# A change to a kernel

A Trainium2 kernel in raw Bass. Each change is traced through the code before it is run; then its result is given, and at the end why.

## The inputs

From the reference program:

~~~python
D_MODEL = 1024
BATCH = 1
SEQ = 256
DEPTH = 1
HEAD_DIM = 64
N_MOBA_HEADS = 6
N_DIL_HEADS = 6
N_MEM_HEADS = 4
N_MEM = 256
MOBA_BLOCK = 256
MOBA_TOPK = 3
MOBA_QCHUNK = 128
DIL_PATTERNS = ((128, 1), (512, 4), (2048, 16))
DIL_BLOCK = 128
D_FF = 2816
CONV_WIDTH = 3
ROPE_THETA = 10000.0
EPS = 1e-6
N_BRANCHES = 3
MOBA_W = N_MOBA_HEADS * HEAD_DIM
DIL_W = N_DIL_HEADS * HEAD_DIM
MEM_W = N_MEM_HEADS * HEAD_DIM
IN_COLS = 3 * MOBA_W + 3 * DIL_W + MEM_W + N_BRANCHES * D_MODEL
DEPTH_2 = 2
CHUNK = 64
Q_BLOCK = 128
LN_EPS = 1e-5
DEEPNORM_ALPHA = (2 * DEPTH_2) ** 0.25
DEEPNORM_BETA = (8 * DEPTH_2) ** -0.25
FFN_RES = 0.5
H_A = 8
HD_A = 64
ROT_A = HD_A // 4
ROPE_THETA_2 = 500000.0
A_W = H_A * 2 * HD_A
H_B = 16
P_B = 64
D_INNER = H_B * P_B
G_B = 2
N_B = 128
CONV_B = 4
CONV_DIM = D_INNER + 2 * G_B * N_B
H_C = 16
HD_C = 64
C_W = H_C * HD_C
N_BRANCH = 3
BR_W = 1024
_SEGMENTS = (A_W, A_W, A_W, D_INNER, CONV_DIM, H_B, C_W, C_W, C_W, N_BRANCH * D_MODEL)
def setup_inputs(seed=0):
    out = dict(first_inputs(seed))
    for name, value in second_inputs(seed + 1).items():
        if name != "x":
            out[name + "_2"] = value
    return out
def setup_inputs(seed=0):
    import zlib
    import numpy as np
    out = dict(_drawn_inputs(seed))
    spreads = {}
    factors = {'mix_norm_g': 8.0,
     'mem_norm_g': 8.0,
     'moba_q_norm_g': 8.0,
     'moba_k_norm_g': 8.0,
     'dil_q_norm_g': 8.0,
     'dil_k_norm_g': 8.0,
     'mem_q_norm_g': 8.0,
     'mem_k_norm_g': 8.0,
     'ffn_norm_g': 3.871,
     'ffn_conv_b': 7.688,
     'gate_bias_2': 8.0,
     'diff_lambda_2': 6.242,
     'diff_subln_g_2': 33.284,
     'ssm_conv_b_2': 8.0,
     'ssm_A_log_2': 27.856,
     'ssm_D_2': 29.426,
     'ssm_norm_g_2': 26.473}
    for name, (base, spread) in spreads.items():
        noise = np.random.default_rng([zlib.crc32(name.encode()), seed]).standard_normal(out[name].shape)
        drawn = base * np.exp(spread * noise) if base else spread * noise
        out[name] = jnp.asarray(drawn.astype(out[name].dtype))
    for name, factor in factors.items():
        out[name] = (out[name] * factor).astype(out[name].dtype)
    return out
~~~

## The kernel

This version passes the check below. Parts that the changes do not touch are left out, as marked.

~~~python
from contextlib import ExitStack
import numpy as np
import concourse.bass as bass
from concourse import mybir
ALU = mybir.AluOpType
ACT = mybir.ActivationFunctionType
F32 = mybir.dt.float32
F32R = mybir.dt.float32r
I32 = mybir.dt.int32
AX_X = mybir.AxisListType.X
P = 128
D = 1024
TOK = 256
T = TOK // P
KD = D // P
FF = 2816
KF = FF // P
FFC = KF // 2
HD = 64
BANK = 512
# ... lines 21 to 28 stand in the diff
LN_EPS = 1e-5
SCALE = HD ** -0.5
# ... lines 31 to 39 left out
PAIRS = 8
BRANCH_TILES = (3, 3, 2)
MIX = dict(qa=0, ka=1024, va=2048, zb=3072, xbc=4096, dt=5632, qc=5648, kc=6672, vc=7696, gate=8720)
NH = 16
DH = 8
# ... lines 45 to 61 left out
def constants():
# ... lines 63 to 84 left out
    half = 8
# ... lines 86 to 98 left out
    def __init__(self, name, index, mode, srcs, act, pair, evacs=1):
        self.name, self.index, self.mode, self.srcs, self.act = name, index, mode, srcs, act
        self.pair, self.evacs = pair, evacs
# ... lines 102 to 107 left out
        c.slot0 = self.slot
# ... lines 109 to 121 left out
    return [[(s, i - lag) for s, lag in zip(stages, lags) if 0 <= i - lag < n]
            for i in range(n + max(lags))]
# ... lines 124 to 132 stand in the diff
                while done < len(beats) and done < rate * halves:
                    steps += beats[done]
                    done += 1
        prev = c
    return steps + [("drain", prev)], beats[done:]
def plan_block1(plan):
# ... lines 139 to 143 left out
    beats = [[("pair1", p), ("pair1", p + 1)] for p in range(0, PAIRS, 2)]
    beats += beats_of(2 * PAIRS, ("out1", "turn1", "score1"), (3, 2, 0))
    return head, beats
def plan_layer(plan):
    def a(name, n, pair, evacs=1, w="w_mix_in_2", act="xT"):
        return Chunk(name, n, "A", [(w, h, MIX.get(name, 0) + n * BANK) for h in range(2)], act, pair, evacs)
    def b(name, n, pair, w="w_mix_in_2", act="xT"):
# ... lines 151 to 154 left out
    ffn1 = plan.ffn({"index": 0})
    ffn1["after"] = list(plan.free)
    mix = [plan.chunk(j[0](j[1], j[2], i % 2, *j[3:])) for i, j in enumerate(jobs)]
# ... lines 158 to 164 left out
    ffn2 = plan.ffn({"index": 1})
    return ffn1, mix, out, ffn2
def with_splits(steps, end):
    all_ = []
    for step in steps:
        all_.append(step)
# ... lines 171 to 181 stand in the diff
    beats += [[("snorm", 0), ("snorm", 1)]]
    tail = beats_of(NH, ("osplit", "kout", "ksum", "ksoft", "kscore"), (4, 3, 2, 1, 0))
    tail[1].append(("bsplit", 0))
    tail[1].append(("bsplit", 1))
# ... lines 186 to 192 stand in the diff
    branch = [c for c in mix if c.name == "branch"]
    before(("dout", 2 * DH - 1), ("drain", z[0]))
    before(("drain", z[0]), ("sout", 1))
# ... lines 196 to 202 stand in the diff
    head1, beats1 = plan_block1(plan)
    branch1_slot0 = plan.slot
    plan.slot += 4
    out1 = [plan.chunk(Chunk("out1", n, "A", [("w_out", h, n * BANK) for h in range(2)], "mT", n)) for n in range(2)]
    ffn0 = plan.ffn({"index": None})
    start = (plan.slot, list(plan.free))
    ffn1, mix, out2, ffn2 = plan_layer(plan)
    SLOT_LAP = plan.slot - start[0]
# ... lines 211 to 217 left out
    with ctx:
        def sb(name, shape, dt=F32):
            return ctx.enter_context(nc.sbuf_tensor(name, shape, dt))
        def sem(name):
            return ctx.enter_context(nc.semaphore(name))
# ... lines 223 to 226 left out
        ring, ring_lo = both("ring", [P, SLOTS, SLOT])
        ring_hi = sb("ring_hi", [P, HIGHS, SLOT], F32R)
# ... lines 229 to 249 left out
        oA, xs = qa, ka
# ... lines 251 to 254 left out
        memT = wide[:, 16:24, :]
# ... lines 256 to 266 left out
        small = sb("small", [P, 256])
        cols = sb("cols", [P, 256])
        rows = sb("rows", [P, 2, P])
        bcast = sb("bcast", [P, 4 * HD + 3 * NH])
# ... lines 271 to 274 left out
        act_j = sb("act_j", [P, P])
        pos = sb("pos", [P, T], I32)
        ps = ctx.enter_context(nc.psum_tensor("ps", [P, 8, BANK], F32))
        S0, S1, TB, OB = 4, 5, 6, 7
# ... lines 279 to 281 left out
        ident, ones, after, from_on = (cst(n) for n in ("ident", "ones", "after", "from_on"))
# ... lines 283 to 285 left out
        multiplied, in_loaded, par1_loaded, par_loaded, rows1_loaded = (sem(n) for n in ("multiplied", "in_loaded", "par1_loaded", "par_loaded", "rows1_loaded"))
# ... lines 287 to 292 left out
        prob1_turned, prob1_copied, out1_ready, out1_copied, branch1_free = (sem(n) for n in ("prob1_turned", "prob1_copied", "out1_ready", "out1_copied", "branch1_free"))
        mixed1, q_turned, q_copied, k_turned, k_copied = (sem(n) for n in ("mixed1", "q_turned", "q_copied", "k_turned", "k_copied"))
        d_score, d_masked, d_peak, d_exp, d_w = (sem(n) for n in ("d_score", "d_masked", "d_peak", "d_exp", "d_w"))
        d_turned, d_copied, d_out, d_sq, d_norm = (sem(n) for n in ("d_turned", "d_copied", "d_out", "d_sq", "d_norm"))
        oa_turned, oa_copied, lam_arg, lam_exp, lam_ready = (sem(n) for n in ("oa_turned", "oa_copied", "lam_arg", "lam_exp", "lam_ready"))
        dt_ready, dt_arg, dt_log, dt_done, z_exp = (sem(n) for n in ("dt_ready", "dt_arg", "dt_log", "dt_done", "z_exp"))
        xbc_begun, xbc_exp, xbc_done, xs_turned, xs_copied = (sem(n) for n in ("xbc_begun", "xbc_exp", "xbc_done", "xs_turned", "xs_copied"))
        cb_ready, cb_masked, seg_built, seg_ready, seg_exp = (sem(n) for n in ("cb_ready", "cb_masked", "seg_built", "seg_ready", "seg_exp"))
        l_ready, y_ready, y_gated, y_sq, y_sum = (sem(n) for n in ("l_ready", "y_ready", "y_gated", "y_sq", "y_sum"))
# ... lines 302 to 312 stand in the diff
            return lap(L, k + 1, 6)
        CHAIN_LAP = 2000
        class Chain:
            def __init__(self, eng, s):
                self.eng, self.sem, self.n, self.L = eng, s, 0, None
            def link(self, ins):
                self.n += 1
                ins.then_inc(self.sem, 1)
# ... lines 321 to 328 left out
        def _(sp):
# ... lines 330 to 342 left out
            def load(L, s, src):
                w, half, c0 = src
# ... lines 345 to 395 left out
            with sp.Fori(0, LAYERS) as L:
# ... lines 397 to 402 left out
                at = ROWS2["gate_b"]
                sp.dma_start(rows[at:at + 24, 0, :], ins["gate_bias_2"][bass.ds(L, 1)].rearrange("l r (a b) -> (l r a) b", b=P)).then_inc(rows_loaded, 16)
                at = ROWS2["norm"]
                sp.dma_start(rows[at:at + 8, 0, :], row("ssm_norm_g_2")).then_inc(rows_loaded, 16)
                at = ROWS2["subln"]
# ... lines 408 to 429 left out
        def tiles(b):
            return ps[:, b, :].rearrange("p (f n) -> p f n", n=TOK)
        def wait_drained(eng, L, c):
            for b, n in c.need.items():
# ... lines 434 to 446 stand in the diff
                pe.matmul(out_, stat[0], mov[0], start=first, stop=False)
                pe.matmul(out_, stat[0], mov[1], start=False, stop=False)
                return pe.matmul(out_, stat[1], mov[0], start=False, stop=last)
# ... lines 450 to 476 stand in the diff
                    for j in js:
                        for side in range(2):
                            b = 2 * j + side
                            s = s0 + b
# ... lines 481 to 493 stand in the diff
                if before_down:
                    before_down()
                for b in range(4):
                    pe.wait_ge(drained[b], lap(L, f["free0"][b] + FFC // 2 + (b < 2), FREE_LAP[b]))
# ... lines 498 to 512 stand in the diff
                    for g in range(2):
                        for k in range(4):
# ... lines 515 to 539 left out
            def score1(u):
                p, qt, nk = u // 2, u % 2, keys1(u)
# ... lines 542 to 544 left out
                for m in range(2):
                    r = slice(HD * m, HD * (m + 1))
                    mm = pe.matmul(ps[:, S0 + m, (u % 2) * TOK:(u % 2) * TOK + nk], qT[r, p, qt * P:(qt + 1) * P],
# ... lines 548 to 561 left out
            def out1_of(u):
# ... lines 563 to 569 left out
                for m in range(2):
                    for k in range(nt):
                        v = V_COL[p] + HD * m
                        mm = pe.matmul(ps[HD * m:HD * (m + 1), OB, (u % 4) * P:(u % 4 + 1) * P], tok1[:, k, v:v + HD],
                                       wt[:, u % 2, (m * nt + k) * P:(m * nt + k + 1) * P],
                                       start=(k == 0), stop=(k == nt - 1))
# ... lines 576 to 584 stand in the diff
                    score1(step[1])
                elif step[0] == "turn1":
# ... lines 587 to 590 left out
            for c in head1[-2:]:
                wait_drained(pe, None, c)
            for j in range(4):
# ... lines 594 to 613 stand in the diff
            with pe.Fori(0, LAYERS) as L:
# ... lines 615 to 619 left out
                def dt():
                    pe.wait_ge(par_loaded, lap(L, 5 * 16, 5 * 16))
                    for t in range(T):
                        for k in range(KD):
                            for part in acts["xT"]:
                                mm = pe.matmul(ps[:, OB, t * NH:(t + 1) * NH], part[:, k, t * P:(t + 1) * P].bitcast(F32), dtw[:, k, :],
                                               start=(k == 0 and part is xT_hi), stop=(k == KD - 1 and part is xT_lo))
                    mm.then_inc(dt_ready, 1)
                def turn_qk(j):
# ... lines 629 to 640 left out
                def dscore(u):
                    h, qt = u // 2, u % 2
# ... lines 643 to 647 left out
                    for m in range(2):
                        r = slice(HD * m, HD * (m + 1))
                        mm = pe.matmul(ps[:, S0 + m, (u % 2) * TOK:(u % 2) * TOK + nk], qT[r, h, qt * P:(qt + 1) * P],
                                       kT[r, h, 0:nk], start=True, stop=True)
                    mm.then_inc(d_score, 1)
                def dturn(u):
# ... lines 654 to 662 left out
                def dout(u):
                    h, nt = u // 2, 1 + u % 2
                    pe.wait_ge(d_copied, lap(L, u + 1, 2 * DH))
                    if u == 0:
                        for n in (4, 5):
# ... lines 668 to 681 stand in the diff
                        for t in range(T):
                            tr = pe.transpose(ps[:, TB + j % 2, (2 * h + t) * P:(2 * h + t + 1) * P],
                                              oA[:, t, (2 * j + h) * P:(2 * j + h + 1) * P], ident)
# ... lines 685 to 703 left out
                def cb(g):
# ... lines 705 to 708 left out
                def sdecay(u):
# ... lines 710 to 770 left out
                attention = dict(turn_qk=turn_qk, dscore=dscore, dturn=dturn, dout=dout, turn_oa=turn_oa, turn_xs=turn_xs,
                                 cb=cb, sdecay=sdecay, sout=sout, snorm=snorm, kscore=kscore, ksum=ksum, kout=kout)
# ... lines 773 to 775 left out
                wait_xT(L, 5)
# ... lines 777 to 794 stand in the diff
        @block.scalar
        def _(act):
            chain = Chain(act, act_chain)
            def norm_cols(L, event, g, b, dst, hi):
                for t in range(T):
                    act.wait_ge(hat_turned, lap(L, 4 * event + 2 * t + 1, 12))
                    for k in range(4):
# ... lines 802 to 804 left out
                        elif b is None:
                            ins_ = act.activation(o, i, ACT.Copy, scale=g[:, k:k + 1])
                        else:
                            ins_ = act.activation(o, i, ACT.Identity, scale=g[:, k:k + 1], bias=b[:, k:k + 1])
# ... lines 809 to 819 stand in the diff
            def sigmoid(places, done):
# ... lines 821 to 825 left out
            def squares(src, event):
                for t in range(T):
# ... lines 828 to 831 left out
                    act.activation(wide[:, 4:8, :].rearrange("p a n -> p (a n)"), src[:, t, :], ACT.Square,
                                   accum_out=small[:, 64 + 2 * event + t:65 + 2 * event + t]).then_inc(sq_ready, 1)
# ... lines 834 to 844 stand in the diff
                down_splits(L, f)
            def ffn_conv(f):
                def up(it, js):
                    for j in js:
                        for side in range(2):
                            split(None, f["slot0"] + 2 * j + side + HIGHS, it)
                        act.wait_ge(multiplied, f["slot0"] + 2 * j + 2 + it * 4)
# ... lines 852 to 898 left out
            def score1(u):
                nk, at = keys1(u), (u % 4) * 16
# ... lines 901 to 907 left out
            def turn1(u):
# ... lines 909 to 911 left out
                act.activation(wt[:, u % 2, 0:2 * keys1(u)], ps[:, TB, 0:2 * keys1(u)], ACT.Copy).then_inc(prob1_copied, 1)
            def out1_of(u):
                act.wait_ge(out1_ready, u + 1)
                for place in (o1T, acts["o1T"][0]):
                    ins_ = act.activation(place[:, u // 2, (u % 2) * P:(u % 2 + 1) * P], ps[:, OB, (u % 4) * P:(u % 4 + 1) * P], ACT.Copy)
                ins_.then_inc(out1_copied, 1)
            for step in steps1:
# ... lines 919 to 925 stand in the diff
                    score1(step[1])
                elif step[0] == "turn1":
# ... lines 928 to 930 left out
            for j in range(4):
                split(None, branch1_slot0 + j + HIGHS)
                act.wait_ge(mixed1, j + 1)
                act.activation(xT_hi[:, 2 * j:2 * j + 2, :], mT[:, 2 * j:2 * j + 2, :], ACT.Copy).then_inc(m_hi, 1)
# ... lines 935 to 941 left out
            with act.Fori(0, LAYERS) as L:
# ... lines 943 to 1026 left out
                def turn_qk(j):
# ... lines 1028 to 1032 left out
                def dscore(u):
                    nk, at = P * (1 + u % 2), (u % 4) * 16
# ... lines 1035 to 1041 left out
                def dturn(u):
                    nk = P * (1 + u % 2)
                    act.wait_ge(d_turned, lap(L, u + 1, 2 * DH))
                    if u >= 2:
# ... lines 1046 to 1057 stand in the diff
                        act.wait_ge(lam_ready, lap(L, 1, 1))
                    for place in (qT, kT_r):
                        ins_ = act.activation(place[:, 2 * j:2 * j + 2, :], tiles(TB + j % 2), ACT.Copy, scale=small[:, 166:167])
                    ins_.then_inc(oa_copied, 1)
                def turn_xs(j):
                    act.wait_ge(xs_turned, lap(L, j + 1, 4))
                    act.activation(xs[:, :, 2 * j * P:(2 * j + 2) * P], tiles(TB + j % 2), ACT.Copy).then_inc(xs_copied, 1)
                def sdecay(u):
# ... lines 1066 to 1106 left out
                attention = dict(turn_qk=turn_qk, dscore=dscore, dturn=dturn, dout=dout, turn_oa=turn_oa, turn_xs=turn_xs,
                                 sdecay=sdecay, snorm=snorm, bsplit=bsplit, kscore=kscore, ksum=ksum, kout=kout, drain=drain)
# ... lines 1109 to 1114 left out
                split(L, mix[0].slot0 + 1)
                for step in mixed:
# ... lines 1117 to 1123 stand in the diff
                    split(L, slot)
                act.preload_act_table(ACT.Silu)
# ... lines 1126 to 1131 left out
        def _(dve):
# ... lines 1133 to 1135 left out
            def ask_root(L, ins_):
                ins_.then_inc(root_asked, 1)
                roots[0] += 1
# ... lines 1139 to 1147 stand in the diff
            def hidden_parts(L, f, it, j):
                k = bass.ds(it * 4 + 2 * j, 2)
                dve.tensor_copy(h2_hi[:, k, :], h2[:, k, :]).then_inc(h_hi, 1)
                dve.wait_ge(h_hi, lap(L, f["h0"] + j + 1, 2 * FFC) + it * 2)
                low(h2_lo[:, k, :], h2[:, k, :], h2_hi[:, k, :]).then_inc(h_lo, 1)
# ... lines 1153 to 1178 left out
                    dve.tensor_scalar(xhat[:, t, :], src[:, t, :], r, float(D) ** 0.5, ALU.mult, ALU.mult).then_inc(hat_ready, 1)
            def ffn_mul(L, f):
# ... lines 1181 to 1192 stand in the diff
                    up(it, range(2))
                up(FFC // 2, range(1))
                down_splits(L, f)
            def ffn_conv(f):
                def up(it, js):
                    for j in js:
# ... lines 1199 to 1201 left out
                        for tap in (1, 0):
# ... lines 1203 to 1205 left out
                            for side, dst in enumerate((act_s, conv_s)):
                                for ft in range(2):
                                    tile = it * 4 + (2 * j + ft + side * KF)
                                    o = dst[:, j, ft * TOK + s:(ft + 1) * TOK]
                                    ins_ = dve.scalar_tensor_tensor(
# ... lines 1211 to 1312 left out
            def peak(L, u, nk, per, masked, peak_):
                at = (u % 4) * 16
# ... lines 1315 to 1318 left out
            def score1(u):
                p, qt, nk = u // 2, u % 2, keys1(u)
# ... lines 1321 to 1331 left out
            def turn1(u):
                nk, at = keys1(u), (u % 4) * 16
# ... lines 1334 to 1336 left out
                for m in range(2):
                    e = ex[:, u % 2, m * nk:(m + 1) * nk]
                    ins_ = dve.tensor_scalar(e, e, small[:, at + 4 + m:at + 5 + m], None, ALU.mult)
                ins_.then_inc(prob1, 1)
            for step in steps1:
# ... lines 1342 to 1348 stand in the diff
                    turn1(step[1])
            for p in range(0, PAIRS, 2):
                dve.wait_ge(out1_copied, 2 * p + 4)
                low(acts["o1T"][1][:, p:p + 2, :], o1T[:, p:p + 2, :], acts["o1T"][0][:, p:p + 2, :]).then_inc(o1_split, 1)
            dve.wait_ge(gate_ready, 12)
            for j in range(4):
                b = 4 * (j % 2)
                dve.wait_ge(multiplied, branch1_slot0 + j + 1)
# ... lines 1357 to 1359 left out
                for r in range(3):
                    e = wide[:, 8 * r + 2 * j:8 * r + 2 * j + 2, :].rearrange("p a n -> p (a n)")
                    ins_ = dve.tensor_tensor(parts[r], bank(b + r), e, ALU.mult)
# ... lines 1363 to 1396 left out
            with dve.Fori(0, LAYERS) as L:
# ... lines 1398 to 1424 left out
                def drain(c):
# ... lines 1426 to 1446 left out
                    elif c.name == "xbc":
                        for j in range(2):
                            dve.wait_ge(xbc_begun, lap(L, 2 * c.index + j + 1, 6))
                            for s in (1, 2, 3):
                                for f in range(2):
                                    k = P + (3 - s) * N_XBC + 4 * c.index + 2 * j + f
                                    o = conv_s[:, j, f * TOK + s:(f + 1) * TOK]
                                    ins_ = dve.scalar_tensor_tensor(o, tiles(2 * p + j)[:, f, 0:TOK - s], cols[:, k:k + 1], o, ALU.mult, ALU.add)
# ... lines 1455 to 1471 left out
                    elif c.name == "branch":
# ... lines 1473 to 1475 left out
                        for j in range(2):
# ... lines 1477 to 1481 left out
                            if c.r:
                                dve.wait_ge(drained[b], lap(L, c.need[b] + 1, FREE_LAP[b]))
                                ins_ = dve.tensor_tensor(m, m, conv_s[:, j, :], ALU.add)
# ... lines 1485 to 1494 left out
                def dt():
# ... lines 1496 to 1500 left out
                    dve.tensor_reduce(small[:, 160:162], pr, AX_X, ALU.add).then_inc(lam_arg, 1)
# ... lines 1502 to 1504 left out
                    link(dve.tensor_tensor(small[:, 164:165], small[:, 163:164], small[:, 162:163], ALU.subtract))
                    link(dve.tensor_scalar(small[:, 166:167], cols[:, ROWS2["subln"]:ROWS2["subln"] + 1], small[:, 169:170], None, ALU.mult))
# ... lines 1507 to 1513 stand in the diff
                    link(dve.tensor_tensor(two(0), ps[:, OB, 0:T * NH].rearrange("p (t h) -> p t h", t=T), over_t(bcast[:, 256:272]), ALU.add))
                    sync()
# ... lines 1516 to 1520 left out
                def turn_qk(j):
# ... lines 1522 to 1524 left out
                def dscore(u):
                    qt = u % 2
# ... lines 1527 to 1535 left out
                def dturn(u):
                    nk, at = P * (1 + u % 2), (u % 4) * 16
                    dve.wait_ge(d_exp, lap(L, u + 1, 2 * DH))
# ... lines 1539 to 1541 left out
                    link(dve.reciprocal(small[:, at + 4:at + 6], small[:, at + 2:at + 4]))
                    sync()
                    link(dve.tensor_scalar(e0, e0, small[:, at + 4:at + 5], None, ALU.mult))
# ... lines 1545 to 1556 stand in the diff
                    low(qT_r[:, k, :], qT[:, k, :], kT_r[:, k, :]).then_inc(oa_split, 1)
                def bsplit(g):
                    k = slice(4 * g, 4 * g + 4)
                    dve.wait_ge(ob_hi, lap(L, g + 1, 2))
                    low(zT_lo[:, k, :], zT[:, k, :], xbc_r[:, k, :]).then_inc(ob_split, 1)
# ... lines 1562 to 1566 left out
                def cb(g):
                    dve.wait_ge(cb_ready, lap(L, g + 1, 2))
                    dve.tensor_tensor(cbm[:, g, :], ps[:, S0 + g, 0:CAUS], cst("causal"), ALU.mult).then_inc(cb_masked, 1)
                def sdecay(u):
# ... lines 1571 to 1576 left out
                    for t, r in enumerate((slice(0, TOK), slice(TOK, CAUS))):
                        ins_ = dve.scalar_tensor_tensor(lmat[:, u % 2, r], ex[:, u % 2, r], dts[:, 2, t * NH + u:t * NH + u + 1],
                                                        cbm[:, g, r], ALU.mult, ALU.mult)
                    ins_.then_inc(l_ready, 1)
                def sout(u):
# ... lines 1582 to 1588 stand in the diff
                        dve.tensor_tensor(zT[:, p, :], s, zT[:, p, :], ALU.mult).then_inc(y_gated, 1)
                def snorm(g):
                    dve.wait_ge(y_root, lap(L, g + 1, 2))
                    r = sm[:, g, 0:TOK]
                    for k in range(4 * g, 4 * g + 4):
                        w = cols[:, ROWS2["norm"] + k:ROWS2["norm"] + k + 1]
                        ins_ = dve.scalar_tensor_tensor(zT[:, k, :], zT[:, k, :], w, r, ALU.mult, ALU.mult)
                    ins_.then_inc(o_b, 1)
                def kscore(u):
# ... lines 1598 to 1604 left out
                    dve.scalar_tensor_tensor(z, ps[:, S0 + u % 2, 0:CAUS], SCALE, cst("strict_neg"), ALU.mult, ALU.add).then_inc(s_masked, 1)
                    dve.wait_ge(s_masked, lap(L, u + 1, NH))
                    dve.scalar_tensor_tensor(lmat[:, u % 2, :], z, -1.0, z, ALU.mult, ALU.max).then_inc(s_abs, 1)
                def ksoft(u):
                    dve.wait_ge(s_log, lap(L, u + 1, NH))
                    b = lmat[:, u % 2, :]
                    dve.scalar_tensor_tensor(b, sm[:, u % 2, 0:CAUS], 0.0, b, ALU.max, ALU.add).then_inc(s_soft, 1)
                def ksum(u):
# ... lines 1613 to 1619 stand in the diff
                ffn_mul(L, ffn1)
                turn_rows()
                layer_norm(0, ffn1["slot0"] + 3 * FFC, FFN_RES / ALPHA, ffn1["after"])
                split(L, mix[0].slot0 + 1)
                for step in mixed:
# ... lines 1625 to 1631 stand in the diff
                    split(L, slot)
                layer_norm(1, out2[1].slot0 + 2, 1 / ALPHA, out2[1].after)
                split(L, ffn2["slot0"] + 1)
# ... lines 1635 to 1638 left out
        def _(pool):
# ... lines 1640 to 1654 left out
            def root(L, a):
                roots[0] += 1
                pool.wait_ge(root_asked, lap(L, roots[0], ROOTS_LAP))
                n = a.shape[-1]
                pool.tensor_tensor(a, a, cst("minus_half").to_broadcast([P, n]), ALU.pow).then_inc(root_done, 1)
# ... lines 1660 to 1669 left out
            with pool.Fori(0, LAYERS) as L:
# ... lines 1671 to 1680 left out
                def sdecay(u):
# ... lines 1682 to 1686 left out
                    for n, (m, t) in enumerate(((after, 0), (after, 1), (ones, 1))):
                        ins_ = pool.tensor_tensor(seg_w[:, u % 2, n * P:(n + 1) * P], m,
                                                  dts[:, 4, t * NH + u:t * NH + u + 1].to_broadcast([P, P]), ALU.mult)
                    ins_.then_inc(seg_built, 1)
                residual(0)
# ... lines 1692 to 1700 stand in the diff
            pool.wait_ge(x_ready, x_count(LAYERS, 0))
# ... lines 1702 to 1724 left out
~~~

## The check

Each version is built for the chip and then run in the instruction-level simulator with its race detector on. The run must end, and the outputs must be finite and agree with the reference within bounds. A version can fail by a data race, a semaphore race, a deadlock, NaN or inf, wrong values, a read of memory that it has not written, or a refusal by the build. The simulator fills memory that was never written with NaN and refuses most reads of bytes that still belong to an earlier tile. The race detector takes semaphore waits and drains, with what follows from them, as order. Queue order serves between TensorE's matmuls and transposes, except in the row-tile case below; on another engine it does not order a compute instruction's write after an earlier compute instruction's read, whatever the distance. It also counts as data races, when nothing orders them, two engines on one PSUM bank and 32-partition quadrant, reads included; two matmuls from different row tiles of one tiling mode into one bank and quadrant; and two Pool instructions in which different Q7 cores both read or both write the same 16 partitions, the cores being counted from each operand's start partition. A wait on an engine's compute instruction covers its earlier compute instructions. Most reads of SBUF or PSUM bytes last written under another tensor's name are refused, padding included.

## Change 1, to the kernel above

~~~diff
--- before.py
+++ after.py
@@ -21,8 +21,9 @@
 LAYERS = 2
 SLOTS = 4
 HIGHS = 2
+HALVES = 2
 SLOT = 2048
-RATE1, RATE2 = 2.0, 1.75
+RATE1, RATE2 = 1.0, 0.875
 ALPHA = (2 * LAYERS) ** 0.25
 FFN_RES = 0.5
 RMS_EPS = 1e-6
@@ -124,9 +125,9 @@
 def woven(chunks, beats, first, rate):
     steps, done, halves, prev = [], 0, 0, None
     for n, c in enumerate(chunks):
-        for half in range(2):
-            steps.append(("half", c, half))
-            if half == 0 and prev is not None:
+        for part in range(2 * HALVES):
+            steps.append(("half", c, part // HALVES, part % HALVES))
+            if part == 0 and prev is not None:
                 steps.append(("drain", prev))
             if n >= first:
                 halves += 1
@@ -171,11 +172,12 @@
         if step[0] == "half":
             s = step[1].slot0 + step[2] + HIGHS
             if s < end:
-                all_.append(("split", s))
+                all_.append(("split", s, step[3]))
     return all_
 def mixer_steps(mix):
     beats = [[("turn_qk", 2 * j), ("turn_qk", 2 * j + 1)] for j in range(4)]
     beats += beats_of(2 * DH, ("dout", "dturn", "dscore"), (3, 2, 0))
+    beats += [[("dnorm", 0)]]
     beats += [[("turn_oa", 0), ("turn_oa", 1)], [("turn_oa", 2), ("turn_oa", 3)]]
     beats += [[("turn_xs", 0), ("turn_xs", 1)], [("turn_xs", 2), ("turn_xs", 3)], [("cb", 0), ("cb", 1)]]
     beats += beats_of(NH, ("sout", "sdecay"), (2, 0))
@@ -186,7 +188,7 @@
     beats += tail
     steps, rest = woven(mix, beats, 6, RATE2)
     assert not rest
-    steps.insert(steps.index(("half", mix[6], 0)), ("dt",))
+    steps.insert(steps.index(("half", mix[6], 0, 0)), ("dt",))
     def before(a, b):
         assert steps.index(a) < steps.index(b), (a, b)
     z = [c for c in mix if c.name == "zb"]
@@ -196,7 +198,7 @@
     before(("drain", z[1]), ("sout", NH // 2 + 1))
     before(("sout", NH - 1), ("drain", branch[0]))
     for b, last in ((0, ("turn_oa", 3)), (2, ("bsplit", 1)), (4, ("osplit", NH - 1))):
-        before(last, ("half", branch[b], 0))
+        before(last, ("half", branch[b], 0, 0))
     return steps
 def program(nc, ins, out):
     plan = Plan()
@@ -302,11 +304,11 @@
         o_b, s_score, s_masked, s_abs, s_log = (sem(n) for n in ("o_b", "s_score", "s_masked", "s_abs", "s_log"))
         s_soft, s_sum, s_arg, s_exp, s_out = (sem(n) for n in ("s_soft", "s_sum", "s_arg", "s_exp", "s_out"))
         s_copied, mixed_sem, out_stored = (sem(n) for n in ("s_copied", "mixed_sem", "out_stored"))
-        w_hi, w_lo, h_hi, h_lo, gate_ready = (sem(n) for n in ("w_hi", "w_lo", "h_hi", "h_lo", "gate_ready"))
+        w_hi, w_lo, h_hi, h_lo, gate_ready, first_used = (sem(n) for n in ("w_hi", "w_lo", "h_hi", "h_lo", "gate_ready", "first_used"))
         o1_split, m_hi, m_split, y_root = (sem(n) for n in ("o1_split", "m_hi", "m_split", "y_root"))
         oa_split, ob_hi, ob_split, oc_split = (sem(n) for n in ("oa_split", "ob_hi", "ob_split", "oc_split"))
         root_asked, root_done = sem("root_asked"), sem("root_done")
-        ROOTS_LAP = 3 * T + 2 * DH
+        ROOTS_LAP = 3 * T + 1
         def lap(L, k, per):
             return k if L is None else L * per + k
         def x_count(L, k):
@@ -434,13 +436,21 @@
                 eng.wait_ge(drained[b], lap(L, n + c.evacs, FREE_LAP[b]))
         def wait_products(eng, L, c, more=0):
             eng.wait_ge(multiplied, lap(L, c.slot0 + 2, SLOT_LAP) + more)
+        by_rows = {c.slot0 + h for c in head1 + out1 + mix + out2 if c.mode == "A" for h in range(2)}
+        by_rows |= {f["slot0"] + 2 * FFC + i for f in (ffn0, ffn1, ffn2) for i in range(FFC)}
+        def half_of(place, s, q):
+            if s in by_rows:
+                return place[:, q * SLOT // HALVES:(q + 1) * SLOT // HALVES]
+            return place.rearrange("p (k n) -> p k n", n=TOK)[:, :, q * P:(q + 1) * P]
         def wait_loaded(eng, L, s, more=0):
             extra = 16 * (len(BRANCH_TILES) - 1) if s >= branch1_slot0 else 0
             eng.wait_ge(w_loaded[s % SLOTS], lap(L, 16 * (s // SLOTS + 1) + extra, 16 * SLOT_LAP // SLOTS) + more)
         @block.tensor
         def _(pe):
-            def wait_block(L, s, more=0):
-                pe.wait_ge(w_lo, lap(L, s + 1, SLOT_LAP) + more)
+            def wait_block(L, s, q, it=0):
+                pe.wait_ge(w_lo, lap(L, HALVES * s + q + 1, HALVES * SLOT_LAP) + it * (HALVES * SLOTS))
+            def used(mm, q):
+                mm.then_inc(multiplied if q else first_used, 1)
             def block(s, n):
                 return [a.rearrange("p (k n) -> p k n", n=n) for a in (ring_hi[:, s % HIGHS, :], ring_lo[:, s % SLOTS, :])]
             def product(out_, stat, mov, first, last):
@@ -450,27 +460,26 @@
             def wait_xT(L, event):
                 pe.wait_ge(xT_act, lap(L, 2 * event, 6))
                 pe.wait_ge(xT_dve, lap(L, 2 * event, 6))
-            def half(L, c, h):
+            def half(L, c, h, q):
                 act = acts[c.act]
-                if h == 0:
+                if h == 0 and q == 0:
                     for b, n in c.need.items():
                         if n:
                             pe.wait_ge(drained[b], lap(L, n, FREE_LAP[b]))
                 s = c.slot0 + h
-                wait_block(L, s)
+                wait_block(L, s, q)
                 if c.mode == "A":
                     w = block(s, BANK)
                     for t in range(T):
-                        for k in range(4):
+                        for k in (2 * q, 2 * q + 1):
                             mm = product(bank(2 * c.pair + t), [a[:, 4 * h + k, t * P:(t + 1) * P] for a in act], [v[:, k, :] for v in w],
                                          h == 0 and k == 0, h == 1 and k == 3)
                 else:
                     w = block(s, TOK)
-                    for f in range(2):
-                        for k in range(KD):
-                            mm = product(tiles(2 * c.pair + h)[:, f, :], [v[:, k, f * P:(f + 1) * P] for v in w], [a[:, k, :] for a in act],
-                                         k == 0, k == KD - 1)
-                mm.then_inc(multiplied, 1)
+                    for k in range(KD):
+                        mm = product(tiles(2 * c.pair + h)[:, q, :], [v[:, k, q * P:(q + 1) * P] for v in w], [a[:, k, :] for a in act],
+                                     k == 0, k == KD - 1)
+                used(mm, q)
             def ffn(L, f, event, before_down=None):
                 s0 = f["slot0"]
                 def up(it, js):
@@ -481,13 +490,13 @@
                             if side == 0:
                                 wait_xT(L, event)
                             pe.wait_ge(drained[b], lap(L, f["free0"][b], FREE_LAP[b]) + it)
-                            wait_block(L, s, it * SLOTS)
                             w = block(s, TOK)
-                            for ft in range(2):
+                            for q in range(HALVES):
+                                wait_block(L, s, q, it)
                                 for k in range(KD):
-                                    mm = product(tiles(b)[:, ft, :], [v[:, k, ft * P:(ft + 1) * P] for v in w],
+                                    mm = product(tiles(b)[:, q, :], [v[:, k, q * P:(q + 1) * P] for v in w],
                                                  [a[:, k, :] for a in acts["xT"]], k == 0, k == KD - 1)
-                            mm.then_inc(multiplied, 1)
+                                used(mm, q)
                 with pe.Fori(0, FFC // 2) as it:
                     up(it, range(2))
                 up(FFC // 2, range(1))
@@ -498,15 +507,15 @@
                 pe.wait_ge(h_lo, lap(L, f["h0"] + FFC, 2 * FFC))
                 for i in range(FFC):
                     s = s0 + 2 * FFC + i
-                    wait_block(L, s)
                     w = block(s, D)
-                    for t in range(T):
-                        for n in range(2):
-                            for k in range(2):
+                    for k in range(HALVES):
+                        wait_block(L, s, k)
+                        for t in range(T):
+                            for n in range(2):
                                 mm = product(bank(2 * n + t), [a[:, 2 * i + k, t * P:(t + 1) * P] for a in (h2_hi, h2_lo)],
                                              [v[:, k, n * BANK:(n + 1) * BANK] for v in w],
                                              i == 0 and k == 0, i == FFC - 1 and k == 1)
-                    mm.then_inc(multiplied, 1)
+                        used(mm, k)
             def norm(L, event, src):
                 for t in range(T):
                     pe.wait_ge(hat_ready, lap(L, 2 * event + t + 1, 6))
@@ -576,9 +585,9 @@
                 mm.then_inc(out1_ready, 1)
             for step in steps1:
                 if step[0] == "half":
-                    if step[1].act == "memT" and step[2] == 0:
+                    if step[1].act == "memT" and step[2:] == (0, 0):
                         wait_xT(None, 2)
-                    half(None, step[1], step[2])
+                    half(None, *step[1:])
                 elif step[0] == "pair1":
                     pair1(step[1])
                 elif step[0] == "score1":
@@ -594,20 +603,20 @@
                 s = branch1_slot0 + j
                 if j >= 2:
                     pe.wait_ge(branch1_free, j - 1)
-                wait_block(None, s)
                 w = block(s, TOK)
-                k0 = 0
-                for r, n in enumerate(BRANCH_TILES):
-                    for f in range(2):
+                for q in range(HALVES):
+                    wait_block(None, s, q)
+                    k0 = 0
+                    for r, n in enumerate(BRANCH_TILES):
                         for k in range(k0, k0 + n):
-                            mm = product(tiles(4 * (j % 2) + r)[:, f, :], [v[:, k, f * P:(f + 1) * P] for v in w],
+                            mm = product(tiles(4 * (j % 2) + r)[:, q, :], [v[:, k, q * P:(q + 1) * P] for v in w],
                                          [a[:, k, :] for a in acts["o1T"]], k == k0, k == k0 + n - 1)
-                    k0 += n
-                mm.then_inc(multiplied, 1)
+                        k0 += n
+                    used(mm, q)
             pe.wait_ge(m_split, 4)
             for c in out1:
-                for h in range(2):
-                    half(None, c, h)
+                for part in range(2 * HALVES):
+                    half(None, c, part // HALVES, part % HALVES)
             norm(None, 2, xhat)
             ffn(None, ffn0, 3)
             norm(None, 3, x)
@@ -668,14 +677,14 @@
                             wait_drained(pe, L, mix[n])
                         pe.wait_ge(k_copied, lap(L, 4, 4))
                     else:
-                        pe.wait_ge(d_norm, lap(L, u, 2 * DH))
+                        pe.wait_ge(d_sq, lap(L, u, 2 * DH))
                     for k in range(nt):
                         mm = pe.matmul(ps[:, OB, (u % 4) * P:(u % 4 + 1) * P], wt[:, u % 2, k * P:(k + 1) * P],
                                        va[:, k, h * P:(h + 1) * P], start=(k == 0), stop=(k == nt - 1))
                     mm.then_inc(d_out, 1)
                 def turn_oa(j):
                     if j < 2:
-                        pe.wait_ge(d_norm, lap(L, 2 * DH, 2 * DH))
+                        pe.wait_ge(d_norm, lap(L, T, T))
                     else:
                         pe.wait_ge(oa_copied, lap(L, j - 1, 4))
                     for h in range(2):
@@ -777,18 +786,18 @@
                 for step in mixed:
                     if step[0] == "half":
                         c = step[1]
-                        if c.name == "branch" and c.index == 0 and step[2] == 0:
+                        if c.name == "branch" and c.index == 0 and step[2:] == (0, 0):
                             ready, n = ((oa_split, 4), (ob_split, 2), (oc_split, NH // 2))[c.r]
                             pe.wait_ge(ready, lap(L, n, n))
-                        half(L, c, step[2])
+                        half(L, *step[1:])
                     elif step[0] == "dt":
                         dt()
                     elif step[0] in attention:
                         attention[step[0]](step[1])
                 pe.wait_ge(m_split, lap(L, 8, 4))
                 for c in out2:
-                    for h in range(2):
-                        half(L, c, h)
+                    for part in range(2 * HALVES):
+                        half(L, c, part // HALVES, part % HALVES)
                 norm(L, 5, xhat)
                 ffn(L, ffn2, 6)
                 norm(L, 6, xhat)
@@ -809,11 +818,15 @@
                     chain.link(ins_)
                     chain.sync()
                     act.activation(hi[:, 0:4, t * P:(t + 1) * P], dst[:, 0:4, t * P:(t + 1) * P], ACT.Copy).then_inc(xT_act, 1)
+            def split_half(L, s, q, it=0):
+                if q == 0:
+                    wait_loaded(act, L, s, it * 16)
+                if L is not None or s >= HIGHS:
+                    act.wait_ge(multiplied if q else first_used, lap(L, s - HIGHS + 1, SLOT_LAP) + it * SLOTS)
+                act.activation(half_of(ring_hi[:, s % HIGHS, :], s, q), half_of(ring[:, s % SLOTS, :], s, q), ACT.Copy).then_inc(w_hi, 1)
             def split(L, s, it=0):
-                wait_loaded(act, L, s, it * 16)
-                if L is not None or s >= HIGHS:
-                    act.wait_ge(multiplied, lap(L, s - HIGHS + 1, SLOT_LAP) + it * SLOTS)
-                act.activation(ring_hi[:, s % HIGHS, :], ring[:, s % SLOTS, :], ACT.Copy).then_inc(w_hi, 1)
+                for q in range(HALVES):
+                    split_half(L, s, q, it)
             def down_splits(L, f):
                 for s in range(f["slot0"] + 2 * FFC + HIGHS, f["slot0"] + 3 * FFC + f["ahead"]):
                     split(L, s)
@@ -834,11 +847,11 @@
             def ffn_silu(L, f):
                 def up(it, js):
                     for j in js:
+                        split(L, f["slot0"] + 2 * j + HIGHS, it)
                         act.wait_ge(multiplied, lap(L, f["slot0"] + 2 * j + 1, SLOT_LAP) + it * 4)
                         act.wait_ge(drained[2 * j + 1], lap(L, f["free0"][2 * j + 1], FREE_LAP[2 * j + 1]) + it)
                         act.activation(act_s[:, j, :], bank(2 * j), ACT.Silu).then_inc(drained[2 * j], 1)
-                        for side in range(2):
-                            split(L, f["slot0"] + 2 * j + side + HIGHS, it)
+                        split(L, f["slot0"] + 2 * j + 1 + HIGHS, it)
                 with act.Fori(0, FFC // 2) as it:
                     up(it, range(2))
                 up(FFC // 2, range(1))
@@ -919,7 +932,7 @@
                 if step[0] == "drain":
                     (drain_tok if step[1].name == "tok" else drain_gate1)(step[1])
                 elif step[0] == "split":
-                    split(None, step[1])
+                    split_half(None, *step[1:])
                 elif step[0] == "pair1":
                     pair1(step[1])
                 elif step[0] == "score1":
@@ -1046,12 +1059,13 @@
                         act.wait_ge(d_out, lap(L, u - 1, 2 * DH))
                     act.activation(wt[:, u % 2, 0:nk], ps[:, TB, (u % 2) * TOK:(u % 2) * TOK + nk], ACT.Copy).then_inc(d_copied, 1)
                 def dout(u):
-                    at = (u % 4) * 16
                     act.wait_ge(d_out, lap(L, u + 1, 2 * DH))
                     if u:
                         act.wait_ge(d_sq, lap(L, u, 2 * DH))
-                    act.activation(act_j[:, :], ps[:, OB, (u % 4) * P:(u % 4 + 1) * P], ACT.Square,
-                                   accum_out=small[:, at + 7:at + 8]).then_inc(d_sq, 1)
+                    o = ps[:, OB, (u % 4) * P:(u % 4 + 1) * P]
+                    act.activation(oA[:, u % 2, (u // 2) * P:(u // 2 + 1) * P], o, ACT.Copy)
+                    n = 184 + (u % 2) * DH + u // 2
+                    act.activation(act_j[:, :], o, ACT.Square, accum_out=small[:, n:n + 1]).then_inc(d_sq, 1)
                 def turn_oa(j):
                     act.wait_ge(oa_turned, lap(L, j + 1, 4))
                     if j == 0:
@@ -1117,7 +1131,7 @@
                     if step[0] == "dt":
                         dt()
                     elif step[0] == "split":
-                        split(L, step[1])
+                        split_half(L, *step[1:])
                     elif step[0] in attention:
                         attention[step[0]](step[1])
                 for slot in range(out2[0].slot0 + HIGHS, ffn2["slot0"] + 1):
@@ -1139,9 +1153,13 @@
                 dve.wait_ge(root_done, lap(L, roots[0], ROOTS_LAP))
             def low(lo, whole, hi):
                 return dve.tensor_tensor(lo, whole, hi.bitcast(F32), ALU.subtract)
+            def split_half(L, s, q, it=0):
+                dve.wait_ge(w_hi, lap(L, HALVES * s + q + 1, HALVES * SLOT_LAP) + it * (HALVES * SLOTS))
+                low(half_of(ring_lo[:, s % SLOTS, :], s, q), half_of(ring[:, s % SLOTS, :], s, q), half_of(ring_hi[:, s % HIGHS, :], s, q))\
+                    .then_inc(w_lo, 1)
             def split(L, s, it=0):
-                dve.wait_ge(w_hi, lap(L, s + 1, SLOT_LAP) + it * SLOTS)
-                low(ring_lo[:, s % SLOTS, :], ring[:, s % SLOTS, :], ring_hi[:, s % HIGHS, :]).then_inc(w_lo, 1)
+                for q in range(HALVES):
+                    split_half(L, s, q, it)
             def down_splits(L, f):
                 for s in range(f["slot0"] + 2 * FFC + HIGHS, f["slot0"] + 3 * FFC + f["ahead"]):
                     split(L, s)
@@ -1181,12 +1199,13 @@
                 def up(it, js):
                     for j in js:
                         b = 2 * j
+                        split(L, f["slot0"] + b + HIGHS, it)
+                        split_half(L, f["slot0"] + b + 1 + HIGHS, 0, it)
                         dve.wait_ge(drained[b], lap(L, f["free0"][b] + 1, FREE_LAP[b]) + it)
                         dve.wait_ge(multiplied, lap(L, f["slot0"] + b + 2, SLOT_LAP) + it * 4)
                         dve.tensor_tensor(h2[:, bass.ds(it * 4 + 2 * j, 2), :].rearrange("p a n -> p (a n)"),
                                           act_s[:, j, :], bank(b + 1), ALU.mult).then_inc(drained[b + 1], 1)
-                        split(L, f["slot0"] + b + HIGHS, it)
-                        split(L, f["slot0"] + b + 1 + HIGHS, it)
+                        split_half(L, f["slot0"] + b + 1 + HIGHS, 1, it)
                         dve.wait_ge(drained[b + 1], lap(L, f["free0"][b + 1] + 1, FREE_LAP[b + 1]) + it)
                         hidden_parts(L, f, it, j)
                 with dve.Fori(0, FFC // 2) as it:
@@ -1342,7 +1361,7 @@
                 if step[0] == "drain":
                     drain1(step[1])
                 elif step[0] == "split":
-                    split(None, step[1])
+                    split_half(None, *step[1:])
                 elif step[0] == "score1":
                     score1(step[1])
                 elif step[0] == "turn1":
@@ -1507,7 +1526,7 @@
                     sync()
                     dve.tensor_tensor(small[:, 165:166], small[:, 164:165], small[:, 168:169], ALU.subtract).then_inc(lam_ready, 1)
                     for m in range(2):
-                        link(dve.tensor_copy(small[HD * m:HD * (m + 1), 176:184], bcast[HD * m:HD * (m + 1), 288 + m:304:2]))
+                        link(dve.tensor_copy(small[HD * m:HD * (m + 1), 168 + 32:176 + 32], bcast[HD * m:HD * (m + 1), 288 + m:304:2]))
                     dve.wait_ge(dt_ready, lap(L, 1, 1))
                     two = lambda n: dts[:, n, :].rearrange("p (t h) -> p t h", t=T)
                     over_t = lambda a: a.unsqueeze(1).to_broadcast([P, T, NH])
@@ -1545,12 +1564,13 @@
                     link(dve.tensor_tensor(small[:, at + 6:at + 7], small[:, at + 5:at + 6], small[:, 165:166], ALU.mult))
                     sync()
                     dve.scalar_tensor_tensor(e0, e1, small[:, at + 6:at + 7], e0, ALU.mult, ALU.add).then_inc(d_w, 1)
-                def dout(u):
-                    h, qt, at = u // 2, u % 2, (u % 4) * 16
-                    dve.wait_ge(d_sq, lap(L, u + 1, 2 * DH))
-                    ask_root(L, dve.tensor_scalar(small[:, at + 8:at + 9], small[:, at + 7:at + 8], 1.0 / P, LN_EPS, ALU.mult, ALU.add))
-                    dve.tensor_scalar(oA[:, qt, h * P:(h + 1) * P], ps[:, OB, (u % 4) * P:(u % 4 + 1) * P],
-                                      small[:, at + 8:at + 9], None, ALU.mult).then_inc(d_norm, 1)
+                def dnorm(_):
+                    r = small[:, 184:184 + 2 * DH]
+                    dve.wait_ge(d_sq, lap(L, 2 * DH, 2 * DH))
+                    ask_root(L, dve.tensor_scalar(r, r, 1.0 / P, LN_EPS, ALU.mult, ALU.add))
+                    for t in range(T):
+                        o = oA[:, t, :].rearrange("p (h d) -> p h d", d=P)
+                        dve.tensor_tensor(o, o, r[:, t * DH:(t + 1) * DH].unsqueeze(2).to_broadcast([P, DH, P]), ALU.mult).then_inc(d_norm, 1)
                 def turn_oa(j):
                     dve.wait_ge(oa_copied, lap(L, j + 1, 4))
                     k = slice(2 * j, 2 * j + 2)
@@ -1582,7 +1602,7 @@
                     if u % 2:
                         p = u // 2
                         dve.wait_ge(y_ready, lap(L, u + 1, NH))
-                        d = small[:, 176 + p:177 + p]
+                        d = small[:, 200 + p:201 + p]
                         s = sm[:, p % 2, 0:TOK]
                         link(dve.scalar_tensor_tensor(s, xbc[:, p, :], d, ps[:, TB + p % 2, 0:TOK], ALU.mult, ALU.add))
                         sync()
@@ -1613,7 +1633,7 @@
                     z = sm[:, u % 2, 0:CAUS]
                     dve.wait_ge(s_sum, lap(L, u + 1, NH))
                     dve.tensor_tensor(z, z, ps[:, TB, 0:CAUS], ALU.subtract).then_inc(s_arg, 1)
-                attention = dict(turn_qk=turn_qk, dscore=dscore, dturn=dturn, dout=dout, cb=cb, sdecay=sdecay, sout=sout,
+                attention = dict(turn_qk=turn_qk, dscore=dscore, dturn=dturn, dnorm=dnorm, cb=cb, sdecay=sdecay, sout=sout,
                                  turn_oa=turn_oa, bsplit=bsplit, osplit=osplit, snorm=snorm, kscore=kscore, ksoft=ksoft, ksum=ksum, drain=drain)
                 for slot in range(HIGHS):
                     split(L, ffn1["slot0"] + slot)
@@ -1625,7 +1645,7 @@
                     if step[0] == "dt":
                         dt()
                     elif step[0] == "split":
-                        split(L, step[1])
+                        split_half(L, *step[1:])
                     elif step[0] in attention:
                         attention[step[0]](step[1])
                 for slot in range(out2[0].slot0 + HIGHS, ffn2["slot0"] + 1):
@@ -1692,9 +1712,8 @@
                 for step in mixed:
                     if step[0] == "sdecay":
                         sdecay(step[1])
-                    elif step[0] == "dout":
-                        at = (step[1] % 4) * 16
-                        root(L, small[:, at + 8:at + 9])
+                    elif step[0] == "dnorm":
+                        root(L, small[:, 184:184 + 2 * DH])
                 residual(1)
                 residual(2)
                 chain.leave()
~~~

### Trace

1. The diff in order.
 - Constants: `HALVES = 2`; both rates are halved.
 - `woven`: steps become `("half", c, h, q)`, four per chunk. `with_splits` emits `("split", s, q)`. One `("dnorm", 0)` beat is added. The `before` keys are lengthened.
 - Semaphores: `first_used` is new; `ROOTS_LAP` goes from 3T+16 to 3T+1.
 - New `by_rows` and `half_of` touch `ring`, `ring_hi`, `ring_lo`.
 - PE: `wait_block` counts halves; `used` increments `first_used` or `multiplied`; `half`, `ffn` and branch1 loops are reordered.
 - PE: `dout` waits on `d_sq`; `turn_oa` waits for `d_norm` at T.
 - ACT: `split_half`; the order in `ffn_silu`; `dout` copies OB to `oA` and squares into `small[184:200]`.
 - DVE: `split_half`, the order in `ffn_mul`, `small[200:208]` for the head copies, `dnorm`.
 - Pool: one root over 16 columns per layer.

2. Semaphore totals. Each slot gives two `w_hi`, two `w_lo`, one `first_used` (q=0) and one `multiplied` (q=1). `wait_block` asks for 2s+q+1, with 2·SLOT_LAP per layer and 2·SLOTS=8 per loop trip. A trip of `up(it, range(2))` has four slots, so eight halves. For s=0 the values are 1, 2; for s=5 they are 11, 12. The counts agree. `multiplied` keeps one per slot, so the unchanged waits on it keep their meaning.

3. The matmul groups. In mode A, q=0 runs k=0,1 for both t, then q=1 runs k=2,3. The two t values use different banks, and start is on h=0, k=0 only. In mode B and the up products, f=q is finished over eight k before the next column region of the same bank starts, so no group is left open. The down products open four banks, each with one start at i=0, k=0. In branch1, each r has its own bank 4(j%2)+r, with q=0 complete before q=1. Each sum stays correct.

4. Attention statistics. Does OB reuse lose an order? PE `dout(u)` now waits `d_sq` ≥ u. ACT does the Copy and then the Square that increments `d_sq`, so the wait covers both reads of OB. Head h, tile qt goes to column 184+8·qt+h, and u=15 gives 199. `dnorm` reads `r[:, t*DH:(t+1)*DH]`, which matches. The last `d_sq` wait covers all `oA` copies. The head copies use 200..207, inside the 256 columns and apart from 184..199. `d_norm` is incremented T=2 times per layer and PE waits `lap(L, T, T)`. Roots per layer: three norms times T, plus one; this equals `ROOTS_LAP`. The old readers of `oA`'s alias `qa` are PE turns, which precede `dout` on PE; ACT's `d_out` wait covers them.

5. Up to down transition. The tail trip `up(FFC // 2, range(1))` splits `slot0+2` and `slot0+3` with it=5. The real slots are slot0+22 and slot0+23, the first down blocks. `half_of` sees slot0+2, not in `by_rows`, so it cuts these down blocks by columns. PE then reads row half k=0 after only the first `w_lo` of the pair. Is that a race? PE first does `pe.wait_ge(h_lo, lap(L, f["h0"] + FFC, 2 * FFC))`. In `ffn_mul`, `split_half(..., 1, it)` stands before `hidden_parts`, and a wait on the eleventh `h_lo` covers both halves of both slots. This closes for the layer FFNs. For `ffn_conv` on DVE the order is in lines left out.

6. The reuse of `ring_hi`. Slot s overwrites slot s-2. ACT's q=0 waits only `first_used` ≥ s-1, which says PE completed q=0 of slot s-2. PE may still be reading q=1 of s-2. That is safe only when the region written for q=0 of s misses the region PE reads for q=1 of s-2.
 - Rows over rows: write 0..1023, read 1024..2047. Disjoint.
 - Columns over columns: write columns 0..127 of each 256 block, read 128..255. Disjoint.
 - Slot0+24 over slot0+22: rows written, and PE reads the down block by rows whatever cut the split used. Disjoint.

7. What of a columns slot over a rows slot? Take `for slot in range(out2[0].slot0 + HIGHS, ffn2["slot0"] + 1)`. With out2 on slots a..a+3, `ffn2["slot0"]` is a+4 if the plan is contiguous, as `layer_norm(1, out2[1].slot0 + 2, ...)` followed by `split(L, ffn2["slot0"] + 1)` indicates. The line building out2 is left out, but its block-1 counterpart is printed: `Chunk("out1", n, "A", ...)` directly followed by `plan.ffn`. Slot a+4 is an up block, not in `by_rows`. ACT q=0 writes columns 0..127 of all eight 256-element blocks, so elements 1024..1151, 1280..1407 and so on are included. It waits `first_used` ≥ a+3, the q=0 completion of slot a+2. PE's q=1 of a+2 reads `v[:, k, :]` for k=2,3, elements 1024..2047 of the same `ring_hi` half. They overlap.

8. Can another wait close it? The preceding ACT step is `split_half(a+3, q=1)`, which waits `multiplied` for slot a+1 only. The `multiplied` wait for a+2 comes in q=1 of slot a+4, after the write. PE's q=1 of a+2 waits for `w_lo` of its own block, not for the later split. So no edge runs from those PE reads to the ACT write. The old `split` waited `multiplied`, which covered the whole block.

9. The mixer has the same fault. `xbc` drains through `tiles(2 * p + j)` (mode B) and `a(...)` makes mode A chunks, so mode changes occur between chunks. The reverse change also fails: rows q=0 writes 0..1023, while a B chunk's q=1 reads columns 128..255 of k=0..3. In `with_splits`, the q=0 split for the next chunk follows `("half", c, 0, 0)`. `("drain", prev)` waits for the previous chunk only, so it adds no order with c's q=1 reads. Block 1 also changes layouts: branch1 slots are absent from `by_rows`, while `head1` has A chunks. The exact order of `head1` is left out.

10. `ring_lo`. Slot s overwrites s-4. DVE waits `w_hi`, which followed `first_used` of s-2, and that PE completion covers all of s-4. This buffer is ordered.

11. Weighing. Counts, groups and the new normalization hold. The fault is the half-block release across a change of cut: an ACT write to `ring_hi` against PE reads of the previous block's second half, with nothing between them. It arises from printed waits on every schedule, and is met first at an early layout change in block 1 or at the out-to-FFN change. The waits themselves advance, so a hang is not indicated. The forecast is a data race on `ring_hi`.

Verdict before the run: it fails with a data race (chance of passing: 6 in 100).

### Result

The version failed with a data race.

~~~text
RaceCondition: Single-core race (core 0)
WRITE(ring_hi) without proper synchronization with prior op READ(ring_hi) which is DVE instruction #169, but this WRITE is only synchronized with DVE instructions through #152.
Prior Instruction I-11255 : DVE TensorTensor wait:S[w_hi]>=22 out=[dt.float32r@ring_r_set+5120:[[8192, 128], [1, 1024]]] in=[dt.float32@ring_set+5120:[[8192, 128], [1, 1024]], dt.float32@ring_hi_set+1024:[[4096, 128], [1, 1024]]] op=AluOpType.subtract  update:S[w_lo]++1
Current Instruction I-8668 : ACT Activation wait:S[first_used]>=11 out=[dt.float32r@ring_hi_set:[[4096, 128], [256, 8], [1, 128]]] in=[dt.float32@ring_set:[[8192, 128], [256, 8], [1, 128]], 0, 1, 0] func=ActivationFunctionType.Copy  update:S[w_hi]++1
~~~

## Trying a fix

Steps 6 to 9 found the fault. `first_used` >= 11 marks the write as slot 12, q=0, cut by columns; `w_hi` >= 22 marks the unfinished read as slot 10, q=1, cut by rows. Step 7 named PE as reader; the reported one is DVE. A whole-block wait orders both.

~~~diff
--- before.py
+++ after.py
@@ -167,4 +167,5 @@
     return ffn1, mix, out, ffn2
 def with_splits(steps, end):
+    modes = {step[1].slot0: step[1].mode for step in steps if step[0] == "half"}
     all_ = []
     for step in steps:
@@ -173,5 +174,8 @@
             s = step[1].slot0 + step[2] + HIGHS
             if s < end:
-                all_.append(("split", s, step[3]))
+                if modes.get(step[1].slot0 + HIGHS) == step[1].mode:
+                    all_.append(("split", s, step[3]))
+                elif step[3] == HALVES - 1:
+                    all_ += [("split", s, q) for q in range(HALVES)]
     return all_
 def mixer_steps(mix):
@@ -506,4 +510,5 @@
                     pe.wait_ge(drained[b], lap(L, f["free0"][b] + FFC // 2 + (b < 2), FREE_LAP[b]))
                 pe.wait_ge(h_lo, lap(L, f["h0"] + FFC, 2 * FFC))
+                wait_block(L, s0 + 2 * FFC + HIGHS - 1, HALVES - 1)
                 for i in range(FFC):
                     s = s0 + 2 * FFC + i
@@ -823,5 +828,6 @@
                     wait_loaded(act, L, s, it * 16)
                 if L is not None or s >= HIGHS:
-                    act.wait_ge(multiplied if q else first_used, lap(L, s - HIGHS + 1, SLOT_LAP) + it * SLOTS)
+                    whole = q or (s in by_rows) != (s - HIGHS in by_rows)
+                    act.wait_ge(multiplied if whole else first_used, lap(L, s - HIGHS + 1, SLOT_LAP) + it * SLOTS)
                 act.activation(half_of(ring_hi[:, s % HIGHS, :], s, q), half_of(ring[:, s % SLOTS, :], s, q), ACT.Copy).then_inc(w_hi, 1)
             def split(L, s, it=0):
~~~

At a change of cut the q=0 write now waits `multiplied`, whose PE matmul followed `w_lo` of both halves, so the DVE and PE reads are ordered. Such a wait placed before a beat could deadlock ACT against PE, so `with_splits` emits both halves after the q=1 product. The extra `wait_block` covers the column-cut first down blocks, `ffn_conv` included. Semaphore totals stay. The remaining risk is a fault in left-out lines or a second one hidden so far. Chance of passing: 77 in 100.

The patched version passed the check.

The run confirms, in the simulator, that the patched version passes; it was not run on a chip. The `whole` wait cures the fault and gives up the early q = 0 release at a change of cut. No run tested the `with_splits` and `wait_block` hunks alone, so neither the deadlock nor a need for the extra wait is shown. The `ffn_conv` part guesses at left-out lines. `with_splits` also delays splits where `modes.get` finds no next chunk.

## Why change 1 failed

The deciding rule comes from the code and the message: the semaphore of a block's first half, `first_used`, frees only the elements that the previous block's own cut puts in its first half, unless PE, which raises it, had already waited for the second-half reads that the next write touches; `multiplied`, which comes after the second half, frees the whole block. Under one cut the two halves are disjoint; across a change between rows and columns they are not. Before the change, the whole-block `split` waited on `multiplied`, which protected these lines. A chip could be harmed too: the Trainium skill's architecture overview calls unsynchronised concurrent access to one memory a real hazard, and here ACT may replace weights that DVE or PE still needs.

The trace in hindsight. Steps 6 to 9 decided it, and they hold. The analysis is incomplete: steps 6, 8 and 11 weigh only PE's q = 1 reads, while the same wait leaves DVE's `low` read open as well. Step 7 worked on the out-to-FFN change; the reported slots fit the early change in block 1 that steps 9 and 11 also named. That out2 uses mode A, and the order of `head1`, rested on left-out lines. The pass supports, for the simulator, the counts in steps 2 and 4. It leaves step 5's doubt about `ffn_conv` on DVE open for the failing version, because the patched version adds a `wait_block` there. No separate second fault was named.

To carry over. When a buffer is released by halves, compare the next writer's cut with the cut used by every reader of the previous block, the splitting engine as well as the matmuls, at each place where the layout changes. Where the cuts differ so that the next write touches elements of the previous block's second half, the first half's semaphore does not free them unless the engine that raises it had already waited for those second-half reads; a semaphore that comes after every read of the whole block does.
